# A change to a kernel

A Trainium2 kernel in raw Bass. Each change is traced through the code before it is run; then its result is given, and at the end why.

## The inputs

From the reference program:

~~~python
D_MODEL = 1024
BATCH = 1
SEQ = 512
DEPTH = 2
CHUNK = 64
N_MEM = 256
N_MIXERS = 4
EPS = 1e-6
ROPE_THETA = 10000.0
A_EXPAND = 128
A_HEADS = D_MODEL // A_EXPAND
A_KDIM = A_EXPAND
A_VDIM = D_MODEL // A_HEADS
A_WIDTH = A_HEADS * A_KDIM
B_KERNEL = 31
B_WIDTH = D_MODEL
C_HEAD_DIM = 64
C_Q_HEADS = D_MODEL // C_HEAD_DIM
C_GROUP = 8
C_KV_HEADS = C_Q_HEADS // C_GROUP
C_WINDOW = 128
C_WINDOW_CHUNKS = C_WINDOW // CHUNK
C_Q_WIDTH = C_Q_HEADS * C_HEAD_DIM
C_KV_WIDTH = C_KV_HEADS * C_HEAD_DIM
D_HEAD_DIM = 64
D_HEADS = D_MODEL // D_HEAD_DIM
D_WIDTH = D_HEADS * D_HEAD_DIM
D_QBLOCK = 128
X_HEADS = 4
X_HEAD_DIM = 128
X_WIDTH = X_HEADS * X_HEAD_DIM
MIX_WIDTH = D_MODEL
OUT_IN = MIX_WIDTH + X_WIDTH
A_IN = 4 * A_WIDTH + X_WIDTH
B_IN = 2 * B_WIDTH + X_WIDTH
C_IN = C_Q_WIDTH + 2 * C_KV_WIDTH + X_WIDTH
D_IN = 3 * D_WIDTH + D_HEADS + X_WIDTH
FFN_HIDDEN = -(-8 * D_MODEL // (3 * 256)) * 256
kernel_name = "hybrid_interleaved_streaming_trunk"
~~~

The reference program's inputs, by name, type and shape:

~~~text
x: float32 [1, 512, 1024]
mem: float32 [1, 256, 1024]
positions: int32 [1, 512]
norm_mix_g: float32 [2, 1024]
norm_ffn_g: float32 [2, 1024]
w_out: float32 [2, 1536, 1024]
xattn_w_kv: float32 [2, 1024, 1024]
ffn_w_gu: float32 [2, 1024, 5632]
ffn_w_down: float32 [2, 2816, 1024]
mem_norm_g: float32 [1024]
final_norm_g: float32 [1024]
a_w_in: float32 [1, 1024, 4608]
a_b_in: float32 [1, 4608]
a_lb_table: float32 [3, 1024]
a_onorm_g: float32 [1, 128]
b_w_in: float32 [1, 1024, 2560]
b_b_in: float32 [1, 2560]
b_dw_w: float32 [1, 31, 1024]
b_dw_b: float32 [1, 1024]
b_ln_g: float32 [1, 1024]
b_ln_b: float32 [1, 1024]
c_w_in: float32 [0, 1024, 1792]
c_b_in: float32 [0, 1792]
c_sinks: float32 [0, 16]
d_w_in: float32 [0, 1024, 3600]
d_b_in: float32 [0, 3600]
~~~

## The kernel

This version passes the check below. Parts that the changes do not touch are left out, as marked.

~~~python
from contextlib import ExitStack
import concourse.bass as bass
from concourse import mybir
F32 = mybir.dt.float32
F32R = mybir.dt.float32r
U32 = mybir.dt.uint32
ALU = mybir.AluOpType
ACT = mybir.ActivationFunctionType
AX_X = mybir.AxisListType.X
P = 128
EPS = 1e-6
CHUNK = 1024
def trunk(nc, x, mem, g_mix, g_ffn, w_out, w_kv, w_gu, w_down, g_mem, g_fin,
          a_w, a_b, a_lb, a_on, b_w, b_b, b_dw, b_dwb, b_lng, b_lnb, out):
    S, D = x.shape[1], x.shape[2]
    M = mem.shape[1]
    KT = D // P
    ST = S // P
    MT = M // P
    XH = 4
    XW = XH * P
    NH = D // P
    FH = w_down.shape[1]
    FT = FH // P
    MIXT = KT + XH
# ... lines 26 to 31 left out
    XSCALE = float(P) ** -0.5
# ... lines 33 to 42 left out
    sizes = [("kv0", 2 * XH), ("xq0", XH), ("val", 2 * GT), ("head", 3 * NH),
# ... lines 44 to 50 left out
    for name, n in (("kv0", XH), ("xq0", XH), ("head", 3 * NH), ("gu0", 2 * FT),
# ... lines 52 to 58 left out
    vec_rows, col, at = [], {}, 0
    for name, ap in (("mix0", g_mix[0]), ("mix1", g_mix[1]), ("ffn0", g_ffn[0]), ("ffn1", g_ffn[1]),
# ... lines 61 to 64 left out
        col[name] = at
# ... lines 66 to 69 left out
    for name, ap in (("b_b", b_b[0]), ("dwb", b_dwb[0]), ("lng", b_lng[0]), ("lnb", b_lnb[0])):
        n = ap.shape[0] // P
        vec_rows.append((1, at, ap.rearrange("(r c) -> r c", c=P), n))
        col[name] = base + at
# ... lines 74 to 81 left out
    col["dw"] = base
    NCOL = base + 2 * half
    with ExitStack() as ctx:
# ... lines 85 to 97 left out
        ones = place("ones", [P, P])
        at_mask = where[0]
        mask = place("mask", [P, MASKED, P])
        cst = place("cst", [P, NCOL])
        headc = place("headc", [P, 6, NH])
# ... lines 103 to 112 left out
        msq = place("msq", [P, S])
        sqsum = place("sqsum", [P, S])
        sq = place("sq", [P, 2, S])
        xgt = place("xgt", [P, 2, S])
        evt = place("evt", [P, 2, S])
        at_kv = where[0]
        KTs = [place("memK0", [P, XH, M])]
        VMs = [place("memV0", [P, MT, XW])]
        KTs.append(place("memK1", [P, XH, M], at=at_kv))
        VMs.append(place("memV1", [P, MT, XW], at=at_kv + 4 * XH * M))
# ... lines 123 to 126 left out
        mixH = place("mixH", [P, MIXT, S], F32R)
        mixL = place("mixL", [P, MIXT, S], F32R)
        at_val = where[0]
        val = place("val", [P, ST, D])
# ... lines 131 to 142 left out
        vbias = place("vbias", [P, D], at=at_tail)
        xq = place("xq", [P, XH, S], at=at_heads)
        prob = place("prob", [P, ST, M], at=at_heads + 4 * XH * S)
        probT = place("probT", [P, MT, S], at=at_heads + 4 * XH * S + 4 * ST * M)
        memH = place("memH", [P, KT, M], F32R, at=arena)
        memL = place("memL", [P, KT, M], F32R, at=arena + 4 * KT * M)
        mrow = place("mrow", [P, MT, D], at=arena + 8 * KT * M)
        xrow = place("xrow", [P, ST, D], at=arena + 8 * KT * M + 4 * MT * D)
        vrow = place("vrow", [P, 4, P], at=arena + 8 * KT * M + 4 * MT * D + 4 * ST * D)
        msc = place("msc", [P, MT, D], at=at_val)
        y = place("y", [P, KT, S], at=at_val)
        PU = PAD + S + 2
# ... lines 155 to 158 left out
        mu = place("mu", [P, S], at=at_tail + 12 * PU + 4 * S)
        NTE, NTL = max(pe_taps[:-1]), pe_taps[-1]
        ysum = mu
        y2 = place("y2", [P, S], at=at_mask)
        rsd = place("rsd", [P, S], at=at_mask)
        mid = place("mid", [P, S], at=at_mask + 4 * S)
# ... lines 165 to 173 left out
        orow = place("orow", [P, ST, D], at=at_val)
        yT = place("yT", [P, KT, S], at=at_xg)
        assert max(where[0], arena + 8 * FT * S) <= nc.sbuf_usable_end, (where, nc.sbuf_usable_end)
        ps = ctx.enter_context(nc.psum_tensor("ps", [P, 8, 512], F32))
        landed = [sem("landed0"), sem("landed1")]
        hi_ready = sem("hi_ready")
        lo_ready = sem("lo_ready")
# ... lines 181 to 200 left out
        pt_done, pt_ready, xo_done, xo_hi, xo_lo = (sem("pt_done"), sem("pt_ready"), sem("xo_done"),
                                                    sem("xo_hi"), sem("xo_lo"))
# ... lines 203 to 210 left out
        mix_lo = sem("mix_lo")
        mix_hi = sem("mix_hi")
# ... lines 213 to 218 left out
        c_sum = sem("c_sum")
        c_mid_pe, c_mid = sem("c_mid_pe"), sem("c_mid")
        c_cent, c_sq, c_sqs = sem("c_cent"), sem("c_sq"), sem("c_sqs")
        c_mu, c_var, c_less = sem("c_mu"), sem("c_var"), sem("c_less")
        c_act, c_norm = sem("c_act"), sem("c_norm")
        f_y, f_tr, f_row, f_row2, s_out = sem("f_y"), sem("f_tr"), sem("f_row"), sem("f_row2"), sem("s_out")
        block = ctx.enter_context(nc.Block())
        HEADS_LOOP = (NH - 2) // 2
        def square_slot(k):
            return (sq if k % 4 < 2 else xgt)[:, k % 2, :]
        def tap_bank(r):
            return 5 if r == KT - 1 else 2 + r % 2
        def turn_bank(layer, h):
            return 6 if layer and h == XH - 1 else 4
# ... lines 233 to 235 left out
        def _(sp):
            def fetch(n, source, shape):
# ... lines 238 to 240 left out
                if not (isinstance(num, int) and num < 2):
                    sp.wait_ge(lo_ready, num - 1)
# ... lines 243 to 245 left out
            def rows(w, k0, c0):
                return w.rearrange("(k p) c -> p k c", p=P)[:, bass.ds(k0, 2), c0:c0 + 512]
            sp.dma_start(mrow[:, :, :], mem[0].rearrange("(t p) d -> p t d", p=P)).then_inc(s_mem, 16)
            for c in range(2 * XH):
# ... lines 250 to 254 left out
                if n == 1:
                    for t in range(ST):
                        sp.dma_start(xrow[:, t, :], x[0, t * P:(t + 1) * P, :]).then_inc(s_x, 16)
                    sp.dma_start(vbias[:, :], a_b[0:1, 2 * D:3 * D].partition_broadcast(P)[:, 0, :]).then_inc(s_vb, 16)
            for layer in range(2):
                if layer == 0:
                    n = first["xq0"]
                    for c in range(XH):
                        fetch((n + c, c % 2), columns(a_w[0], 4 * D + c * P), P)
                    n = first["val"]
                    for c in range(2 * GT):
                        fetch((n + c, c % 2), rows(a_w[0], 2 * (c % GT), 2 * D + 512 * (c // GT)), 512)
                    n = first["head"]
                    with sp.Fori(0, NH // 2) as i:
                        for h in range(2):
                            for j, kind in enumerate((1, 0, 3)):
                                c = 3 * h + j
                                fetch((n + c + i * 6, c % 2), columns(a_w[0], kind * D + h * P + i * (2 * P)), P)
                else:
                    for r in range(KT):
                        for pos, kind, c in rounds[r]:
# ... lines 276 to 280 left out
                            else:
                                fetch((n, n % 2), columns(b_w[0], {"gate": D, "value": 0, "q": 2 * D}[kind] + c * P), P)
# ... lines 283 to 305 left out
        def _(pool):
            step = [0]
            def link(ins):
                step[0] += 1
                ins.then_inc(s_pool, 1)
                pool.wait_ge(s_pool, step[0])
            link(nc.gpsimd.memset(ident[:, :], 1.0))
            link(nc.gpsimd.affine_select(out=ident[:, :], in_=ident[:, :], compare_op=ALU.is_equal, fill=0.0,
                                         base=0, pattern=[[-1, P]], channel_multiplier=1))
            nc.gpsimd.memset(ones[:, :], 1.0).then_inc(s_const, 1)
            link(nc.gpsimd.memset(mask[:, :, :], 0.0))
            link(nc.gpsimd.tensor_copy(mask[:, 0, :], ident[:, :]))
            for lv in range(1, MASKED):
# ... lines 319 to 321 left out
                link(nc.gpsimd.memset(odd, 1.0))
                link(nc.gpsimd.affine_select(out=odd, in_=odd, compare_op=ALU.is_ge, fill=0.0, base=0,
                                             pattern=[[-2 * L, nb], [0, L]], channel_multiplier=1))
                link(nc.gpsimd.affine_select(out=odd, in_=odd, compare_op=ALU.is_ge, fill=0.0, base=L - 1,
                                             pattern=[[2 * L, nb], [0, L]], channel_multiplier=-1))
            nc.gpsimd.memset(small[:, 127:128], 0.0).then_inc(s_const, 1)
            def sum_squares(norm, k0, k1):
                for k in range(max(k0, 1), k1):
# ... lines 330 to 332 left out
                    nc.gpsimd.tensor_tensor(sqsum[:, :], sqsum[:, :], sq[:, k % 2, :], ALU.add).then_inc(sq_sum, 1)
            def lo(base, i=0, k=0):
                num, half, par = at_chunk(base, i, k)
                pool.wait_ge(hi_ready, num + 1)
                nc.gpsimd.tensor_tensor(wL[:, par, :], raw[:, par, :], wH[:, par, :].bitcast(F32),
                                        ALU.subtract).then_inc(lo_ready, 1)
# ... lines 339 to 343 left out
            pool.wait_ge(lo_ready, n + 2)
            with pool.Fori(0, 3 * NH // 2) as i:
                lo(n + 2, i, 2)
                lo(n + 3, i, 2)
            sum_squares(1, 0, KT)
            sum_squares(2, 0, KT)
            for m in range(0, KT, KT // 2):
                pool.wait_ge(m_hi, KT + m + KT // 2)
                nc.gpsimd.tensor_tensor(memL[:, m:m + KT // 2, :], memN[:, m:m + KT // 2, :],
                                        memH[:, m:m + KT // 2, :].bitcast(F32), ALU.subtract).then_inc(m_lo, KT // 2)
            nc.gpsimd.memset(upad[:, 0:PAD], 0.0)
            nc.gpsimd.memset(upad[:, PAD + S:PU], 0.0).then_inc(s_zero, 1)
            pool.wait_ge(lo_ready, first["mix1"] + 2)
            pool.wait_ge(c_dw, 1)
            def sum_tile(k):
                pool.wait_ge(c_y, k + 1)
                if k > 1:
                    pool.wait_ge(c_sum, k - 1)
                nc.gpsimd.tensor_tensor(ysum[:, :], (y[:, 0, :] if k == 1 else ysum[:, :]), y[:, k, :],
                                        ALU.add).then_inc(c_sum, 1)
            def centre_tile(k):
                pool.wait_ge(c_mid, 1)
                pool.wait_ge(c_sum, k)
                nc.gpsimd.tensor_tensor(y[:, k, :], y[:, k, :], mid[:, :], ALU.subtract).then_inc(c_cent, 1)
            def square_sum(k):
                pool.wait_ge(c_sq, k + 1)
                if k > 1:
                    pool.wait_ge(c_sqs, k - 1)
                nc.gpsimd.tensor_tensor(sqsum[:, :], (square_slot(0) if k == 1 else sqsum[:, :]), square_slot(k),
                                        ALU.add).then_inc(c_sqs, 1)
            def diagonals(r):
# ... lines 375 to 378 left out
                for dg, weights, at in ((dH, cst, col["dw"]), (dL, dwl, 0)):
                    w = weights[:, at:at + TAPS * KT].rearrange("p (t k) -> p t k", k=KT)[:, TAPS - n:, r:r + 1]
                    ins = nc.gpsimd.tensor_tensor(dg[:, 0:n, :], ident[:, :].unsqueeze(1).broadcast_to([P, n, P]),
                                                  w.broadcast_to([P, n, P]), ALU.mult)
                ins.then_inc(c_diag, 1)
            diagonals(0)
            for r in range(KT):
                for pos, kind, c in rounds[r]:
                    lo(first["mix1"] + pos + 2)
# ... lines 388 to 399 left out
                nc.gpsimd.tensor_tensor(upL[:, :], upad[:, :], upH[:, :].bitcast(F32), ALU.subtract).then_inc(c_ulo, 1)
# ... lines 401 to 409 left out
        def _(act):
            def hi(base, i=0, k=0):
# ... lines 412 to 417 left out
                nc.scalar.activation(wH[:, par, :], raw[:, par, :], ACT.Copy).then_inc(hi_ready, 1)
            def prep(norm, k):
                done = KT * norm + k
                if norm < 4:
                    act.wait_ge(xg_ready, done + 1)
                    nc.scalar.activation(xgH[:, k, :], xgt[:, k % 2, :], ACT.Copy).then_inc(xg_hi, 1)
# ... lines 424 to 430 left out
                nc.scalar.activation(sqsum[:, :] if k == 0 else sq[:, k % 2, :], xT[:, k, :],
                                     ACT.Square).then_inc(sq_ready, 1)
            def root(norm):
# ... lines 434 to 439 left out
                nc.scalar.activation(rinv[:, :], msq[:, :], ACT.Sqrt).then_inc(r_ready, 1)
            def attn_exp(layer, h):
# ... lines 442 to 445 left out
                for t in range(ST):
                    ins = nc.scalar.activation(prob[:, t, :], ps[:, 6 + t // 2, (t % 2) * M:(t % 2 + 1) * M], ACT.Exp,
                                               bias=small[:, 80 + t:81 + t], scale=XSCALE,
                                               accum_out=small[:, 84 + t:85 + t])
                ins.then_inc(p_exp, 1)
                if layer:
                    act.wait_ge(p_inv, h + 1)
                    for t in range(ST):
                        ins = nc.scalar.activation(prob[:, t, :], prob[:, t, :], ACT.Copy, scale=small[:, 92 + t:93 + t])
                    ins.then_inc(p_norm, 1)
            def attn_pt(layer, h):
                a = XH * layer + h
                act.wait_ge(pt_done, a + 1)
                if a:
                    act.wait_ge(xo_done, a)
                nc.scalar.activation(probT[:, :, :], ps[:, turn_bank(layer, h):turn_bank(layer, h) + MT, :], ACT.Copy).then_inc(pt_ready, 1)
# ... lines 462 to 468 stand in the diff
            for t in range(MT):
                nc.scalar.activation(msc[:, t, :], mrow[:, t, :], ACT.Square,
                                     accum_out=small[:, t:t + 1]).then_inc(m_ss, 1)
            hi(0)
            hi(1)
            act.wait_ge(m_ms, 1)
            nc.scalar.activation(small[:, 4:4 + MT], small[:, 2:2 + MT], ACT.Sqrt).then_inc(m_inv, 1)
            for k in range(KT):
                act.wait_ge(m_g, k + 1)
                nc.scalar.activation(memH[:, k, :], memN[:, k, :], ACT.Copy).then_inc(m_hi, 1)
            act.wait_ge(lbc, 3 + NLB)
            nc.scalar.activation(small[:, 16:16 + NLB * NH], small[:, 16:16 + NLB * NH], ACT.Exp).then_inc(lbe, 1)
# ... lines 481 to 483 left out
            for layer in range(2):
                if layer == 0:
                    n = first["xq0"]
                    for c in range(XH):
# ... lines 488 to 491 left out
                        b = col["a_b"] + 4 * KT + c
                        nc.scalar.activation(xq[:, c, :], evt[:, c % 2, :], ACT.Identity, bias=cst[:, b:b + 1]).then_inc(xq_ready, 1)
# ... lines 494 to 505 left out
                    def head(b, i=0, k=0):
# ... lines 507 to 509 left out
                        for j, (func, dst, c) in enumerate(((ACT.Sigmoid, fb, 1), (ACT.Silu, qb, 0), (ACT.Silu, gb, 3))):
# ... lines 511 to 513 left out
                            if b >= 2 and j == 2:
                                act.wait_ge(mix_lo, h - 1)
# ... lines 516 to 518 left out
                            nc.scalar.activation(dst[:, q, :], evt[:, (b + j) % 2, :], func,
                                                 bias=hc[:, q, c:c + 1]).then_inc(h_act, 1)
# ... lines 521 to 525 left out
                else:
                    def query_bias(c):
                        act.wait_ge(q_free, c + 1)
                        b = col["b_b"] + 2 * KT + c
                        nc.scalar.activation(xq[:, c, :], xgt[:, c % 2, :], ACT.Identity, bias=cst[:, b:b + 1]).then_inc(xq_ready, 1)
                    def square(k):
                        act.wait_ge(c_cent, k + 1)
                        if k >= 4:
                            act.wait_ge(c_sqs, max(k - 4, 1))
                        nc.scalar.activation(square_slot(k), y[:, k, :], ACT.Square).then_inc(c_sq, 1)
                    for r in range(KT):
                        for pos, kind, c in rounds[r]:
# ... lines 538 to 540 left out
                            if kind == "K":
                                act.wait_ge(chunk_done, first["mix1"] + pos + 1)
                                nc.scalar.activation(KTs[1][:, c, :], ps[:, 6, 0:M], ACT.Copy).then_inc(k_free, 1)
                            if kind == "V" and c == XH - 1:
                                act.wait_ge(chunk_done, first["mix1"] + pos + 1)
                                nc.scalar.activation(VMs[1][:, :, :], ps[:, 4:4 + MT, :], ACT.Copy).then_inc(kv_done, 1)
                            if kind == "value":
# ... lines 548 to 552 left out
                                b = col["b_b"] + KT + r
                                nc.scalar.activation(gate[:, :], evt[:, 0, :], ACT.Sigmoid, bias=cst[:, b:b + 1]).then_inc(c_sig, 1)
                                if 1 <= r <= XH:
                                    query_bias(r - 1)
                                act.wait_ge(c_u, r + 1)
                                if r:
                                    act.wait_ge(c_pe, r)
                                nc.scalar.activation(upH[:, :], upad[:, :], ACT.Copy).then_inc(c_uhi, 1)
                                if r > XH:
                                    attn_out(1, r - XH - 1)
                                if r >= XH:
                                    attn_exp(1, r - XH)
                                if r == XH:
                                    act.wait_ge(c_mid_pe, 1)
# ... lines 567 to 572 stand in the diff
                    if layer == 0 and c == 0:
# ... lines 574 to 596 stand in the diff
                    j = b + i
                    hi(first[f"gu{layer}"] + 2 * b + 2, i, 2)
                    if b == 0:
                        root(2 * layer + 1)
                    act.wait_ge(tile_free, tile0[f"gu{layer}"] + 2 * j + 1)
                    if b or layer:
                        act.wait_ge(act_step, 2 * (FT * layer + j) - 1)
                    nc.scalar.activation(xgt[:, 0, :], evt[:, 0, :], ACT.Silu).then_inc(silu_ready, 1)
                    hi(first[f"gu{layer}"] + 2 * b + 3, i, 2)
                ffn(0, 0)
                with act.Fori(0, FT - 1) as i:
                    ffn(1, i)
# ... lines 609 to 627 left out
                if layer == 0:
                    for m in range(0, KT, KT // 2):
                        nc.scalar.activation(memH[:, m:m + KT // 2, :], memN[:, m:m + KT // 2, :],
                                             ACT.Copy).then_inc(m_hi, KT // 2)
            root(4)
            act.wait_ge(r_ready, 5)
            for t in range(ST):
                act.wait_ge(f_tr, KT)
                nc.scalar.activation(orow[:, t, GT * P:].rearrange("p (k c) -> p k c", c=P), ps[:, GT:KT, t * P:(t + 1) * P],
                                     ACT.Copy, scale=small[:, 68 + t:69 + t]).then_inc(f_row2, 1)
        @block.vector
        def _(dve):
            V = nc.vector
            own = [0]
            def link(ins):
                own[0] += 1
                ins.then_inc(lbc, 1)
                dve.wait_ge(lbc, own[0])
            def lo(base, i=0, k=0):
                num, half, par = at_chunk(base, i, k)
                if isinstance(num, int) and num >= NCH:
                    return
                dve.wait_ge(hi_ready, num + 1)
                V.tensor_tensor(wL[:, par, :], raw[:, par, :], wH[:, par, :].bitcast(F32),
                                ALU.subtract).then_inc(lo_ready, 1)
            def gain(norm, k):
                done = KT * norm + k
                if norm == 4:
                    dve.wait_ge(x_upd, done + 1)
                    V.tensor_scalar(yT[:, k, :], xT[:, k, :], cst[:, col["fin"] + k:col["fin"] + k + 1], None,
                                    ALU.mult).then_inc(f_y, 1)
# ... lines 659 to 664 left out
                V.tensor_scalar(xgt[:, k % 2, :], xT[:, k, :], cst[:, col[name] + k:col[name] + k + 1], None,
                                ALU.mult).then_inc(xg_ready, 1)
            def gain_lo(norm, k):
# ... lines 668 to 670 left out
                V.tensor_tensor(xgL[:, k, :], xgt[:, k % 2, :], xgH[:, k, :].bitcast(F32),
                                ALU.subtract).then_inc(xg_lo, 1)
# ... lines 673 to 679 left out
            def mean_square(norm):
                dve.wait_ge(stat_done, norm + 1)
                if norm in (0, 4):
                    link(V.tensor_scalar(small[:, 64:64 + ST], ps[:, 7 if norm else 3, 0:ST], 1.0 / D, EPS, ALU.mult, ALU.add))
# ... lines 684 to 687 left out
                link(V.tensor_scalar(msq[:, :], ps[:, 4 if norm == 2 else 2, :], 1.0 / D, EPS, ALU.mult, ALU.add))
                V.reciprocal(msq[:, :], msq[:, :]).then_inc(ms_ready, 1)
            def scaled(par):
                return V.tensor_tensor(evt[:, par, :], ps[:, par, :], rinv[:, :], ALU.mult)
            def attn_max(layer, h):
                a = XH * layer + h
                dve.wait_ge(sc_done, a + 1)
                link(V.reduce_max(small[:, 88:88 + ST], ps[:, 6:8, :].rearrange("p b (t m) -> p (b t) m", m=M), AX_X))
                V.tensor_scalar(small[:, 80:80 + ST], small[:, 88:88 + ST], -XSCALE, None,
                                ALU.mult).then_inc(mx_ready, 1)
            def attn_norm(layer, h):
                a = XH * layer + h
                dve.wait_ge(p_exp, a + 1)
                if layer:
                    V.reciprocal(small[:, 92:92 + ST], small[:, 84:84 + ST]).then_inc(p_inv, 1)
                    return
                link(V.reciprocal(small[:, 92:92 + ST], small[:, 84:84 + ST]))
                V.tensor_tensor(prob[:, :, :], prob[:, :, :],
                                small[:, 92:92 + ST].unsqueeze(2).broadcast_to([P, ST, M]),
                                ALU.mult).then_inc(p_norm, 1)
# ... lines 708 to 714 stand in the diff
            V.reciprocal(small[:, 2:2 + MT], small[:, 2:2 + MT]).then_inc(m_ms, 1)
            dve.wait_ge(s_tr, 1)
            V.tensor_copy(cst[:, :], ps[:, 3, 0:NCOL]).then_inc(s_cst, 1)
            dve.wait_ge(m_inv, 1)
            for t in range(MT):
                V.tensor_scalar(mrow[:, t, :], mrow[:, t, :], small[:, 4 + t:5 + t], None, ALU.mult).then_inc(m_row, 1)
            lo(0)
            lo(1)
            dve.wait_ge(s_cst, 1)
            for k in range(KT):
                dve.wait_ge(m_tr, k + 1)
                V.tensor_scalar(memN[:, k, :], ps[:, 4 + k % 4, 0:M], cst[:, col["mem"] + k:col["mem"] + k + 1],
                                None, ALU.mult).then_inc(m_g, 1)
                dve.wait_ge(m_hi, k + 1)
                V.tensor_tensor(memL[:, k, :], memN[:, k, :], memH[:, k, :].bitcast(F32),
                                ALU.subtract).then_inc(m_lo, 1)
            table = [cst[:, col[f"lb{r}"]:col[f"lb{r}"] + NH] for r in range(NLB)]
            shifted = small[:, 16:16 + NLB * NH].rearrange("p (r h) -> p r h", h=NH)
            top = small[:, 8:8 + NH]
            link(V.tensor_tensor(top, table[0], table[1], ALU.max))
            link(V.tensor_tensor(top, top, table[2], ALU.max))
            for r in range(NLB):
                link(V.tensor_tensor(shifted[:, r, :], table[r], top, ALU.subtract))
            dve.wait_ge(lbe, 1)
            link(V.tensor_tensor(top, shifted[:, 0, :], shifted[:, 1, :], ALU.add))
            link(V.tensor_tensor(top, top, shifted[:, 2, :], ALU.add))
            link(V.reciprocal(top, top))
            link(V.tensor_tensor(headc[:, 4, :], shifted[:, 0, :], top, ALU.mult))
            link(V.tensor_scalar(headc[:, 5, :], headc[:, 4, :], -1.0, 1.0, ALU.mult, ALU.add))
            link(V.tensor_copy(headc[:, 0:4, :], cst[:, col["a_b"]:col["a_b"] + 4 * NH].rearrange("p (k h) -> p k h", h=NH)))
            link(V.tensor_copy(dwh[:, :], cst[:, col["dw"]:col["dw"] + TAPS * KT]))
            V.tensor_tensor(dwl[:, :], cst[:, col["dw"]:col["dw"] + TAPS * KT], dwh[:, :].bitcast(F32), ALU.subtract).then_inc(c_dw, 1)
            for c in range(2 * XH):
                n = first["kv0"] + c
                lo(n + 2)
# ... lines 750 to 752 left out
                elif c == 2 * XH - 1:
                    V.tensor_copy(VMs[0][:, :, :], ps[:, 4:4 + MT, :]).then_inc(kv_done, 1)
# ... lines 755 to 758 left out
            for layer in range(2):
                if layer == 0:
                    n = first["xq0"]
                    for c in range(XH):
                        lo(n + c + 2)
# ... lines 764 to 772 left out
                    for h in range(XH):
                        attn_max(0, h)
                        attn_norm(0, h)
                        lo(n + 2 * h + 2)
                        lo(n + 2 * h + 3)
                        c = 2 * h + 1
                        if c % GT == GT - 1:
                            dve.wait_ge(chunk_done, n + c + 1)
                            for t in range(ST):
                                V.scalar_tensor_tensor(out=val[:, t, 512 * (c // GT):512 * (c // GT + 1)], in0=ps[:, t, :],
                                                       scalar=small[:, 68 + t:69 + t],
                                                       in1=vbias[:, 512 * (c // GT):512 * (c // GT + 1)],
                                                       op0=ALU.mult, op1=ALU.add).then_inc(v_done, 1)
                        attn_lo(0, h)
# ... lines 787 to 789 left out
                    def level(lv, h, q):
# ... lines 791 to 796 left out
                        if lv == 0:
                            V.tensor_tensor(A, A, fb[:, q, :], ALU.mult).then_inc(lv_ready, 1)
                        elif lv <= 8:
# ... lines 800 to 804 left out
                            V.tensor_tensor(Ao, Ao, T[:, :, 0:1].broadcast_to([P, nb, L]), ALU.mult)
                            ins = V.tensor_tensor(Be, Be, T[:, :, 1:2].broadcast_to([P, nb, L]), ALU.mult)
                            if lv <= 7:
                                ins = V.tensor_tensor(sums(lv), T[:, :, 0], T[:, :, 1], ALU.mult)
# ... lines 809 to 819 left out
                    def out_ms(h):
                        dve.wait_ge(o_stat, h + 1)
                        V.tensor_scalar(oinv[:, :], ps[:, 5, :], 1.0 / P, EPS, ALU.mult, ALU.add).then_inc(o_step, 1)
                        dve.wait_ge(o_step, 4 * h + 1)
                        V.reciprocal(oinv[:, :], oinv[:, :]).then_inc(o_ms, 1)
                    def out_split(h, q):
                        dve.wait_ge(o_inv, h + 1)
                        V.tensor_tensor(mixt[:, :], ps[:, 4, :], oinv[:, :], ALU.mult).then_inc(o_step, 1)
                        dve.wait_ge(o_step, 4 * h + 2)
                        V.scalar_tensor_tensor(out=mixt[:, :], in0=mixt[:, :], scalar=cst[:, col["a_on"]:col["a_on"] + 1],
                                               in1=gb[:, q, :], op0=ALU.mult, op1=ALU.mult).then_inc(o_step, 1)
                        dve.wait_ge(o_step, 4 * h + 3)
                        V.tensor_scalar(mixH[:, bass.ds(h, 1), :], mixt[:, :].unsqueeze(1), 1.0, None, ALU.mult).then_inc(o_step, 1)
                        dve.wait_ge(o_step, 4 * h + 4)
                        V.tensor_tensor(mixL[:, bass.ds(h, 1), :], mixt[:, :].unsqueeze(1),
                                        mixH[:, bass.ds(h, 1), :].bitcast(F32), ALU.subtract).then_inc(mix_lo, 1)
                    def head(b, i=0, k=0):
# ... lines 837 to 839 left out
                        V.tensor_scalar(hc[:, q, :].unsqueeze(2), headc[:, :, bass.ds(h, 1)], 1.0, None, ALU.mult).then_inc(hc_ready, 1)
# ... lines 841 to 858 left out
                        V.tensor_scalar(vh[:, q, :, :], val[:, :, bass.ds(h * P, P)], 1.0, None, ALU.mult).then_inc(k_ready, 1)
                    def forget(h, q):
                        dve.wait_ge(hc_ready, h + 1)
                        dve.wait_ge(h_act, 3 * h + 1)
                        V.tensor_scalar(fb[:, q, :], fb[:, q, :], hc[:, q, 5:6], hc[:, q, 4:5], ALU.mult, ALU.add).then_inc(t_ready, 1)
                        dve.wait_ge(t_ready, h + 1)
                        V.tensor_scalar(kb[:, q, :], fb[:, q, :], -1.0, 1.0, ALU.mult, ALU.add)
# ... lines 866 to 870 left out
                else:
                    tapped = [0]
                    def taps(r, t0, t1):
                        for t in range(t0, t1):
                            w = cst[:, col["dw"] + t * KT + r:col["dw"] + t * KT + r + 1]
                            u = upad[:, t:t + S]
                            if t == 0:
                                b = col["dwb"] + r
                                ins = V.tensor_scalar(y[:, r, :], u, w, cst[:, b:b + 1], ALU.mult, ALU.add)
                            elif t == 1:
                                ins = V.tensor_scalar(y2[:, :], u, w, None, ALU.mult)
                            else:
                                dve.wait_ge(c_tap, tapped[0] - 1)
                                to = y2[:, :] if t % 2 else y[:, r, :]
                                ins = V.scalar_tensor_tensor(out=to, in0=u, scalar=w, in1=to, op0=ALU.mult, op1=ALU.add)
# ... lines 886 to 895 left out
                    for r in range(KT):
# ... lines 897 to 911 left out
                        b = col["b_b"] + r
                        V.scalar_tensor_tensor(out=upad[:, PAD:PAD + S], in0=evt[:, 1, :], scalar=cst[:, b:b + 1],
                                               in1=gate[:, :], op0=ALU.add, op1=ALU.mult).then_inc(c_u, 1)
# ... lines 915 to 919 left out
                        if r > XH:
                            attn_lo(1, r - XH - 1)
                        if r >= XH:
                            attn_norm(1, r - XH)
                        taps(r, 8, last)
                        dve.wait_ge(c_tap, tapped[0])
                        V.tensor_tensor(y[:, r, :], y[:, r, :], y2[:, :], ALU.add).then_inc(c_tap, 1)
                        tapped[0] += 1
                        for pos, kind, c in rounds[r]:
                            if kind == "q":
                                dve.wait_ge(chunk_done, first["mix1"] + pos + 1)
                                if c >= 2:
                                    dve.wait_ge(xq_ready, XH + c - 1)
# ... lines 933 to 938 stand in the diff
                    if layer == 0 and c < 3:
                        for lv in range(4 * c, min(4 * c + 4, LV)):
                            level(lv, NH - 1, (NH - 1) % 2)
                            if lv == 0:
                                out_ms(NH - 2)
                            if lv == 2:
                                out_split(NH - 2, NH % 2)
# ... lines 946 to 954 stand in the diff
                        dve.wait_ge(c_sum, KT - 2)
# ... lines 956 to 994 stand in the diff
                        renew(2 * layer + 1, ks)
                def ffn(b, i):
                    j = b + i
                    m = FT * layer + j
                    lo(first[f"gu{layer}"] + 2 * b + 2, i, 2)
                    if b == 0:
                        mean_square(2 * layer + 1)
                        dve.wait_ge(r_ready, 2 * layer + 2)
                        if layer == 0:
                            dve.wait_ge(h_act, 3 * NH)
                        else:
                            dve.wait_ge(mix_hi, KT)
# ... lines 1007 to 1010 left out
                    lo(first[f"gu{layer}"] + 2 * b + 3, i, 2)
# ... lines 1012 to 1015 left out
                    V.tensor_tensor(xgt[:, 1, :], evt[:, 1, :], xgt[:, 0, :], ALU.mult).then_inc(act_step, 1)
                    dve.wait_ge(act_step, 2 * m + 1)
                    V.tensor_scalar(actH[:, bass.ds(j, 1), :], xgt[:, 1, :].unsqueeze(1), 1.0, None, ALU.mult).then_inc(act_step, 1)
                    dve.wait_ge(act_step, 2 * m + 2)
                    V.tensor_tensor(actL[:, bass.ds(j, 1), :], xgt[:, 1, :].unsqueeze(1), actH[:, bass.ds(j, 1), :].bitcast(F32),
                                    ALU.subtract).then_inc(act_lo, 1)
# ... lines 1022 to 1028 left out
                with dve.Fori(0, (pairs - 1) // 2) as i:
                    lo(n + 2, i, 2)
                    lo(n + 3, i, 2)
                lo(n + pairs - 1 + 2)
                dve.wait_ge(chunk_done, n + pairs)
                renew(norm, (0, 1))
                lo(n + pairs + 2)
                renew(norm, (2, 3))
                with dve.Fori(0, (pairs - 3) // 2) as i:
                    lo(n + pairs + 1 + 2, i, 2)
                    lo(n + pairs + 2 + 2, i, 2)
                lo(n + 2 * pairs)
                lo(n + 2 * pairs + 1)
# ... lines 1042 to 1045 left out
            for t in range(ST):
                V.tensor_scalar(orow[:, t, 0:GT * P].rearrange("p (k c) -> p k c", c=P), ps[:, 0:GT, t * P:(t + 1) * P],
                                small[:, 68 + t:69 + t], None, ALU.mult).then_inc(f_row, 1)
        @block.tensor
        def _(pe):
            mm = nc.tensor.matmul
            def exact(out_ap, left, right, start, stop):
                mm(out_ap, left[0], right[0], start=start, stop=False)
                mm(out_ap, left[0], right[1], start=False, stop=False)
                return mm(out_ap, left[1], right[0], start=False, stop=stop)
            def tile_chunk(base, number, i=0, k=0, other=None, width=S, between=None, ready=None, bank=None):
# ... lines 1057 to 1061 left out
                pe.wait_ge(lo_ready, num + 1)
# ... lines 1063 to 1072 left out
            def group_chunk(base, bank, acts, start, stop, i=0, k=0, between=None):
                num, half, par = at_chunk(base, i, k)
                pe.wait_ge(lo_ready, num + 1)
# ... lines 1076 to 1085 left out
            def stat(norm):
                pe.wait_ge(sq_sum, (KT - 1) * (norm + 1))
                if norm in (0, 4):
                    for t in range(ST):
                        ins = mm(ps[:, 7 if norm else 3, t:t + 1], sqsum[:, t * P:(t + 1) * P], ones[:, 0:1], start=True, stop=True)
# ... lines 1091 to 1093 left out
                mm(ps[:, 4 if norm == 2 else 2, :], ones[:, :], sqsum[:, :], start=True, stop=True).then_inc(stat_done, 1)
# ... lines 1095 to 1098 left out
            def attn_scores(layer, h):
# ... lines 1100 to 1103 left out
                for t in range(ST):
                    ins = mm(ps[:, 6 + t // 2, (t % 2) * M:(t % 2 + 1) * M], xq[:, h, t * P:(t + 1) * P], KTs[layer][:, h, :],
                             start=True, stop=True)
                ins.then_inc(sc_done, 1)
            def attn_turn(layer, h):
                a = XH * layer + h
                pe.wait_ge(p_norm, a + 1)
                if a:
                    pe.wait_ge(xo_lo, a)
                for m in range(MT):
                    for t in range(ST):
                        ins = nc.tensor.transpose(ps[:, turn_bank(layer, h) + m, t * P:(t + 1) * P], prob[:, t, m * P:(m + 1) * P], ident[:, :])
                ins.then_inc(pt_done, 1)
            def attn_values(layer, h):
# ... lines 1118 to 1124 stand in the diff
                pe.wait_ge(c_ulo, r + 1)
                if r >= 2:
                    pe.wait_ge(c_y, r - 1)
                dH, dL = diags[2 if r == KT - 1 else r % 2]
                for i in range(pe_taps[r]):
                    t = TAPS - pe_taps[r] + i
                    ins = exact(ps[:, tap_bank(r), :], (dH[:, i, :], dL[:, i, :]), (upH[:, t:t + S], upL[:, t:t + S]),
                                i == 0, i == pe_taps[r] - 1)
                ins.then_inc(c_pe, 1)
            pe.wait_ge(s_const, 1)
            pe.wait_ge(s_rows, 16 * len(vec_rows))
# ... lines 1136 to 1140 left out
            pe.wait_ge(m_row, MT)
            for k in range(KT):
                if k >= 4:
                    pe.wait_ge(m_g, k - 3)
                for t in range(MT):
# ... lines 1146 to 1148 left out
            def memory_values(num, c):
                pe.wait_ge(lo_ready, num + 1)
                par = num % 2
                for kk in range(2):
                    k = 2 * c + kk
                    w = slice(kk * 512, (kk + 1) * 512)
                    for t in range(MT):
# ... lines 1156 to 1173 left out
            for layer in range(2):
# ... lines 1175 to 1180 left out
                if layer == 0:
# ... lines 1182 to 1185 left out
                    for c in range(2 * GT):
# ... lines 1187 to 1192 left out
                        pe.wait_ge(lo_ready, n + c + 1)
# ... lines 1194 to 1206 left out
                    def level(lv, h, q, first_head):
# ... lines 1208 to 1216 left out
                        if lv < MASKED:
                            for b in range(ST):
                                f = slice(b * P, (b + 1) * P)
                                ins = mm(bank[:, f], B[:, f], A[:, f], start=True, stop=True)
                        elif lv == MASKED:
                            for b in range(2):
                                ins = mm(bank[:, b * P:(b + 1) * P], B[:, 2 * b * P:(2 * b + 1) * P],
                                         A[:, (2 * b + 1) * P:(2 * b + 2) * P], start=True, stop=True)
                        else:
                            for b in range(2):
                                ins = mm(bank[:, 2 * b * P:2 * (b + 1) * P], B[:, b * P:(b + 1) * P], A[:, 2 * P:4 * P],
                                         start=True, stop=True)
                        ins.then_inc(lv_done, 1)
                    def head_values(h, q, first_head):
                        pe.wait_ge(lv_taken, (h + 1) * LV)
                        if not first_head:
                            pe.wait_ge(mix_lo, h)
                        for t in range(ST):
                            ins = mm(ps[:, 4, t * P:S], vh[:, q, t, :], att[:, t, t * P:S], start=(t == 0), stop=(t == ST - 1))
                        ins.then_inc(o_done, 1)
                    def head_stat(h, first_head):
# ... lines 1238 to 1240 left out
                        mm(ps[:, 5, :], ones[:, :], osq[:, :], start=True, stop=True).then_inc(o_stat, 1)
# ... lines 1242 to 1258 left out
                else:
                    pe.wait_ge(tile_free, tile0["mix1"])
                    for r in range(KT):
# ... lines 1262 to 1293 left out
                        if r == XH:
                            pe.wait_ge(c_sum, MID - 1)
                            mm(ps[:, 5, :], ones[:, :], ysum[:, :], start=True, stop=True).then_inc(c_mid_pe, 1)
                    tile_taps(KT - 1)
                    pe.wait_ge(c_y, KT - 1)
                n = first[f"out{layer}"]
                NG = MIXT // 2
                pe.wait_ge(tile_free, tile0[f"gu{layer}"])
                for c, (g, kp) in enumerate(out_order[layer]):
                    if kp >= KT // 2 and (layer, c) != (1, 1):
                        pe.wait_ge(xo_lo, XH * layer + 2 * (kp - KT // 2) + 2)
                    beside = None
                    if layer == 0 and c < 3:
                        beside = lambda p: places(4 * c + p, NH, NH)
# ... lines 1308 to 1319 stand in the diff
                            pe.wait_ge(mix_lo, NH * layer + 2 * kp + kk + 1)
                        return mixH[:, 2 * kp + kk, :], mixL[:, 2 * kp + kk, :]
                    group_chunk(n + c, GT * g, mixed,
                                c % NG == 0, c % NG == NG - 1, between=beside)
                n = first[f"gu{layer}"]
                t0 = tile0[f"gu{layer}"]
                tile_chunk(n, t0, ready=2 * layer + 1)
                stat(2 * layer + 1)
                tile_chunk(n + 1, t0 + 1)
                with pe.Fori(0, FT - 1) as i:
                    tile_chunk(n + 2, t0 + 2 + 2 * i, i, 2)
# ... lines 1331 to 1380 left out
~~~

## The check

Each version is built for the chip and then run in the instruction-level simulator with its race detector on. The run must end, and the outputs must be finite and agree with the reference within bounds. A version can fail by a data race, a semaphore race, a deadlock, NaN or inf, wrong values, a read of memory that it has not written, or a refusal by the build. The simulator fills memory that was never written with NaN and refuses most reads of bytes that still belong to an earlier tile.

## Change 1, to the kernel above

~~~diff
--- before.py
+++ after.py
@@ -462,7 +462,7 @@
             def attn_out(layer, h):
                 a = XH * layer + h
                 act.wait_ge(xo_done, a + 1)
-                nc.scalar.activation(mixH[:, KT + h, :], ps[:, 4, :], ACT.Copy).then_inc(xo_hi, 1)
+                nc.scalar.activation(mixH[:, KT + h, :], ps[:, turn_bank(layer, h), :], ACT.Copy).then_inc(xo_hi, 1)
             for group, row, rows, n in vec_rows:
                 act.dma_start(vrow[row:row + n, group, :], rows).then_inc(s_rows, 16)
             act.wait_ge(s_mem, 16)
@@ -567,6 +567,16 @@
                                     nc.scalar.activation(mid[:, :], ps[:, 5, :], ACT.Copy, scale=1.0 / (MID * P)).then_inc(c_mid, 1)
                                 for k in centre[r]:
                                     square(k)
+                def swish(k0, k1):
+                    for k in range(k0, k1):
+                        act.wait_ge(c_norm, k + 2)
+                        if k >= 2:
+                            act.wait_ge(mix_lo, NH + k - 1)
+                        nc.scalar.activation(evt[:, k % 2, :], xgt[:, k % 2, :], ACT.Silu,
+                                             scale=cst[:, col["lng"] + k:col["lng"] + k + 1],
+                                             bias=cst[:, col["lnb"] + k:col["lnb"] + k + 1]).then_inc(c_act, 1)
+                        act.wait_ge(c_act, k + 2)
+                        nc.scalar.activation(mixH[:, k, :], evt[:, k % 2, :], ACT.Copy).then_inc(mix_hi, 1)
                 n = first[f"out{layer}"]
                 NG = MIXT // 2
                 for c in range(2 * NG):
@@ -574,23 +584,20 @@
                         head_out(NH - 2)
                     if layer == 0 and c == 3:
                         head_out(NH - 1)
+                    if layer == 1 and c == 0:
+                        square(KT - 1)
+                    if layer == 1 and c == 1:
+                        swish(0, 2)
                     hi(n + c + 2)
                     if layer == 1 and c == 0:
                         attn_pt(1, XH - 1)
                         attn_out(1, XH - 1)
-                        square(KT - 1)
                         act.wait_ge(c_norm, 1)
                         nc.scalar.activation(rsd[:, :], msq[:, :], ACT.Sqrt).then_inc(c_act, 1)
-                    if layer == 1 and 1 <= c <= 3:
-                        for k in {1: range(0, 6), 2: range(6, 8), 3: range(0)}[c]:
-                            act.wait_ge(c_norm, k + 2)
-                            if k >= 2:
-                                act.wait_ge(mix_lo, NH + k - 1)
-                            nc.scalar.activation(evt[:, k % 2, :], xgt[:, k % 2, :], ACT.Silu,
-                                                 scale=cst[:, col["lng"] + k:col["lng"] + k + 1],
-                                                 bias=cst[:, col["lnb"] + k:col["lnb"] + k + 1]).then_inc(c_act, 1)
-                            act.wait_ge(c_act, k + 2)
-                            nc.scalar.activation(mixH[:, k, :], evt[:, k % 2, :], ACT.Copy).then_inc(mix_hi, 1)
+                    if layer == 1 and c == 1:
+                        swish(2, 6)
+                    if layer == 1 and c == 2:
+                        swish(6, KT)
                     for k in {NG - 1: (0, 1), NG: (2, 3), 2 * NG - 1: range(GT, KT)}.get(c, ()):
                         prep(2 * layer + 1, k)
                 def ffn(b, i):
@@ -708,7 +715,7 @@
             def attn_lo(layer, h):
                 a = XH * layer + h
                 dve.wait_ge(xo_hi, a + 1)
-                V.tensor_tensor(mixL[:, KT + h, :], ps[:, 4, :], mixH[:, KT + h, :].bitcast(F32),
+                V.tensor_tensor(mixL[:, KT + h, :], ps[:, turn_bank(layer, h), :], mixH[:, KT + h, :].bitcast(F32),
                                 ALU.subtract).then_inc(xo_lo, 1)
             dve.wait_ge(m_ss, MT)
             link(V.tensor_scalar(small[:, 2:2 + MT], small[:, 0:MT], 1.0 / D, EPS, ALU.mult, ALU.add))
@@ -933,6 +940,20 @@
                                 V.tensor_tensor(xgt[:, c % 2, :], ps[:, 7, :], rinv[:, :], ALU.mult).then_inc(q_free, 1)
                 def less(k):
                     V.tensor_tensor(y[:, k, :], y[:, k, :], mu[:, :], ALU.subtract).then_inc(c_less, 1)
+                def mixed_lo(k):
+                    dve.wait_ge(mix_hi, k + 1)
+                    V.tensor_tensor(mixL[:, k, :], evt[:, k % 2, :], mixH[:, k, :].bitcast(F32),
+                                    ALU.subtract).then_inc(mix_lo, 1)
+                def normed(k0, k1):
+                    for k in range(k0, k1):
+                        if k >= 2:
+                            dve.wait_ge(c_act, k)
+                        dve.wait_ge(c_less, k + 1)
+                        V.tensor_tensor(xgt[:, k % 2, :], y[:, k, :], rsd[:, :], ALU.mult).then_inc(c_norm, 1)
+                        if k + 3 < KT:
+                            less(k + 3)
+                        if k >= 1:
+                            mixed_lo(k - 1)
                 n = first[f"out{layer}"]
                 NG = MIXT // 2
                 for c in range(2 * NG):
@@ -946,9 +967,6 @@
                     if layer == 0 and c == 3:
                         out_ms(NH - 1)
                         out_split(NH - 1, (NH - 1) % 2)
-                    if c == 0:
-                        dve.wait_ge(lo_ready, n + c + 2)
-                    lo(n + c + 2)
                     if layer == 1 and c == 0:
                         add_taps(KT - 1)
                         dve.wait_ge(c_y, KT)
@@ -956,39 +974,33 @@
                         V.tensor_tensor(ysum[:, :], ysum[:, :], y[:, KT - 1, :], ALU.add).then_inc(c_sum, 1)
                         dve.wait_ge(c_sum, KT - 1)
                         V.tensor_tensor(y[:, KT - 1, :], y[:, KT - 1, :], mid[:, :], ALU.subtract).then_inc(c_cent, 1)
-                        attn_lo(1, XH - 1)
                         dve.wait_ge(c_sq, KT)
                         dve.wait_ge(c_sqs, KT - 2)
                         V.tensor_tensor(sqsum[:, :], sqsum[:, :], square_slot(KT - 1), ALU.add).then_inc(c_sqs, 1)
                         dve.wait_ge(c_mu, 1)
-                        link(V.scalar_tensor_tensor(out=mu[:, :], in0=ps[:, 6, :], scalar=1.0 / D, in1=mid[:, :],
+                        link(V.scalar_tensor_tensor(out=mu[:, :], in0=ps[:, 5, :], scalar=1.0 / D, in1=mid[:, :],
                                                     op0=ALU.mult, op1=ALU.subtract))
                         link(V.tensor_tensor(msq[:, :], mu[:, :], mu[:, :], ALU.mult))
                         dve.wait_ge(c_var, 1)
-                        link(V.scalar_tensor_tensor(out=msq[:, :], in0=ps[:, 7, :], scalar=1.0 / D, in1=msq[:, :],
+                        link(V.scalar_tensor_tensor(out=msq[:, :], in0=ps[:, 4, :], scalar=1.0 / D, in1=msq[:, :],
                                                     op0=ALU.mult, op1=ALU.subtract))
                         link(V.tensor_scalar(msq[:, :], msq[:, :], 0.0, EPS, ALU.max, ALU.add))
                         V.reciprocal(msq[:, :], msq[:, :]).then_inc(c_norm, 1)
-                        for k in range(3):
-                            less(k)
+                        less(0)
+                        attn_lo(1, XH - 1)
                     if layer == 1 and c == 1:
+                        less(1)
+                        less(2)
                         dve.wait_ge(c_act, 1)
-                    if layer == 1 and 1 <= c <= 2:
-                        for k in {1: range(0, 6), 2: range(6, 8)}[c]:
-                            if k >= 2:
-                                dve.wait_ge(c_act, k)
-                            dve.wait_ge(c_less, k + 1)
-                            V.tensor_tensor(xgt[:, k % 2, :], y[:, k, :], rsd[:, :], ALU.mult).then_inc(c_norm, 1)
-                            if k + 3 < KT:
-                                less(k + 3)
-                            if k >= 1:
-                                dve.wait_ge(mix_hi, k)
-                                V.tensor_tensor(mixL[:, k - 1, :], evt[:, (k - 1) % 2, :], mixH[:, k - 1, :].bitcast(F32),
-                                                ALU.subtract).then_inc(mix_lo, 1)
-                        if c == 2:
-                            dve.wait_ge(mix_hi, KT)
-                            V.tensor_tensor(mixL[:, KT - 1, :], evt[:, (KT - 1) % 2, :], mixH[:, KT - 1, :].bitcast(F32),
-                                            ALU.subtract).then_inc(mix_lo, 1)
+                        normed(0, 2)
+                    if c == 0:
+                        dve.wait_ge(lo_ready, n + c + 2)
+                    lo(n + c + 2)
+                    if layer == 1 and c == 1:
+                        normed(2, 6)
+                    if layer == 1 and c == 2:
+                        normed(6, KT)
+                        mixed_lo(KT - 1)
                     ks = {NG - 1: (0, 1), NG: (2, 3), 2 * NG - 1: tuple(range(GT, KT))}.get(c)
                     if ks:
                         dve.wait_ge(chunk_done, n + c + 1 if c != NG else n + NG)
@@ -1118,7 +1130,7 @@
                 a = XH * layer + h
                 pe.wait_ge(pt_ready, a + 1)
                 for m in range(MT):
-                    ins = mm(ps[:, 4, :], VMs[layer][:, m, h * P:(h + 1) * P], probT[:, m, :], start=(m == 0), stop=(m == MT - 1))
+                    ins = mm(ps[:, turn_bank(layer, h), :], VMs[layer][:, m, h * P:(h + 1) * P], probT[:, m, :], start=(m == 0), stop=(m == MT - 1))
                 ins.then_inc(xo_done, 1)
             def tile_taps(r):
                 pe.wait_ge(c_diag, r + 1)
@@ -1308,12 +1320,12 @@
                     if layer == 0 and c == 3:
                         beside = lambda p: head_stat(NH - 1, False) if p == 0 else None
                     if layer == 1 and c == 1:
+                        pe.wait_ge(c_sum, KT - 1)
+                        mm(ps[:, 5, :], ones[:, :], ysum[:, :], start=True, stop=True).then_inc(c_mu, 1)
                         attn_turn(1, XH - 1)
+                        pe.wait_ge(c_sqs, KT - 1)
+                        mm(ps[:, 4, :], ones[:, :], sqsum[:, :], start=True, stop=True).then_inc(c_var, 1)
                         attn_values(1, XH - 1)
-                        pe.wait_ge(c_sum, KT - 1)
-                        mm(ps[:, 6, :], ones[:, :], ysum[:, :], start=True, stop=True).then_inc(c_mu, 1)
-                        pe.wait_ge(c_sqs, KT - 1)
-                        mm(ps[:, 7, :], ones[:, :], sqsum[:, :], start=True, stop=True).then_inc(c_var, 1)
                         pe.wait_ge(xo_lo, 2 * XH)
                     def mixed(kk):
                         if kp < KT // 2:
~~~

### Trace

**Step 1, the hunks in order.**
- ACT `attn_out`: reads `turn_bank(layer, h)` instead of bank 4. Only (1, 3) changes, to bank 6.
- ACT: new `swish(k0, k1)`, using `evt`, `xgt`, `mixH`, `c_norm`, `mix_lo`, `c_act`, `mix_hi`.
- ACT out loop: `square(KT - 1)` moves ahead of `hi(n + 2)`. `swish(0, 2)` moves ahead of `hi(n + 3)`.
- DVE `attn_lo`: same bank change.
- DVE: `mixed_lo` and `normed` are factored out.
- DVE out loop: the wait on `lo_ready` and `lo(n + c + 2)` move behind the layer-1 statistics. Mean is read from bank 5 and variance from bank 4. `attn_lo(1, 3)` moves to the end of c = 0, and `less(1)`, `less(2)` move to c = 1.
- PE `attn_values`: writes `turn_bank`.
- PE c = 1: mean sum into bank 5 first, then turn, variance into bank 4, then values.

Sizes: KT = NH = 8, XH = 4, GT = 4, NG = 6.

**Step 2, bank 5.** Does the mean matmul overwrite the taps of tile 7, since `tap_bank(7)` is 5? DVE reads them in `add_taps(KT - 1)`, then runs `dve.wait_ge(c_y, KT)` and adds to `ysum`, which makes `c_sum` 7. PE waits `c_sum, KT - 1`. The read is therefore finished first. The earlier `mid` read of bank 5 lies before tap 7.

**Step 3, banks 4, 6 and 7.** Bank 4 last held head 2's output (a = 6), read by ACT and by `attn_lo(1, 2)`, which makes `xo_lo` 7. `attn_turn(1, 3)` waits `xo_lo, 7` on the same queue before the variance matmul. Transposes of head 3 fill banks 6 and 7. `attn_values` waits `pt_ready, 8`, so ACT has read both before bank 6 is overwritten. `attn_lo` waits `xo_hi, 8`, so the two reads of bank 6 do not overlap. The later out group on banks 4 to 7 comes behind `xo_lo` 8 and the `mix_lo` waits, which follow DVE's reads of banks 4 and 5. The bank changes hold.

**Step 4, is there a cycle at c = 0 and 1?** ACT: `square(7)` needs `c_cent` 8, now produced without `lo(n + 2)`. Then come `hi(n + 2)`, `attn_pt`, `attn_out`, and Sqrt after `c_norm` 1. PE: `c_sum` 7, turn, `c_sqs` 7, `pt_ready` 8, `xo_lo` 8. DVE: `c_sq` 8, `c_mu`, `c_var`, `c_norm` 1, `less(0)`, then `xo_hi` 8 and `lo(n + 2)`. Each wait has its producer earlier in this order. At c = 1, `normed(0, 2)` brings `c_norm` to 3 and `mixed_lo(0)` needs `mix_hi` 1, given by `swish(0, 2)` before `hi(n + 3)`. In `normed(2, 6)`, k = 5 reaches `c_norm` 7, and `swish` k = 5 needs `mix_lo` 12, given by `mixed_lo(3)`. At c = 2, k = 7 needs `c_norm` 9 and `mix_lo` 14, both reached. The printed waits close no cycle.

**Step 5, buffers.** Is `xgt[:, 0]` still square slot 6 when `normed` writes it? DVE waited `c_sqs, KT - 2`, so the Pool sum has read it. Slot 7 is read by DVE and its sum is then waited on through `c_var`. `less(k)` changes `y` only after `c_sq` 8, so the squares have read it. `rsd` follows `c_norm` 1, after the taps' use of the aliased `y2`.

**Step 6, the waits that moved behind DVE's statistics.** In the old order DVE ran `lo(n + 2)` first, containing `dve.wait_ge(hi_ready, num + 1)`. ACT issues `hi(n + 2)` only after every round, so after the waits of `square(0)` to `square(6)`. The old DVE increments of `c_sum` and `c_cent` therefore came after ACT had passed `act.wait_ge(c_cent, 7)` for `square(6)`. That edge is now gone. What replaces it?

`c_cent` has two incrementing engines: Pool in `centre_tile(k)`, k = 0 to 6, and DVE for tile 7. ACT's `square(6)` waits only for the count 7. If DVE's increment arrives while Pool has made six, the count is 7 and `square(6)` may read `y[:, 6, :]` before Pool subtracts `mid`.

**Step 7, does another wait order DVE behind Pool's centring of tile 6?** DVE's remaining printed waits are `c_y` 8, `c_sum` 6 and `c_sum` 7. `c_sum` 6 is made by `sum_tile(6)`. `centre_tile(6)` itself waits `c_sum, 6`, so it comes after that increment. `c_sum` 7 is DVE's own. `c_sq` 8 and `c_sqs` 6 are waited on only after DVE's `c_cent` increment.

Could the tap path order it? `add_taps(7)` depends on PE's `c_pe` 8, hence on Pool's `upL` of round 7 and on ACT's `upH` of round 7. On ACT, `for k in centre[r]: square(k)` stands after `upH` and after `attn_exp(1, 3)`. Its last DVE need is `p_inv` 8 from `attn_norm(1, 3)`, which precedes DVE's remaining round-7 taps. So ACT's wait for `square(6)`, if in round 7, is not ordered before DVE's increment.

On Pool, the placement of `sum_tile(6)` and `centre_tile(6)` is in lines left out. Only a placement ahead of `upL` of round 7 would restore the order. `sum_tile(6)` needs `c_y` 7, and PE issues tile 7's taps after its loop, so tile 6's taps fall late, in round 7.

**Step 8, the other shared counters.** On `c_sum`, DVE waits for all six Pool increments before its own. On `c_sqs` it likewise waits `KT - 2` first. On `lo_ready`, the `n + 2` wait still stands directly before `lo(n + 2)`. Of the shared counters that DVE raises at c = 0 of layer 1, only `c_cent` lacks such a wait.

**Step 9, forecast.** Banks, counts and progress hold. The fault expected first is on `c_cent`: the wait for 7 in `square(6)` can be met by Pool's seventh increment or by DVE's, now that the `hi_ready` wait no longer precedes DVE's. A racing read of `y[:, 6, :]` would be its consequence. The remaining doubt is the unseen Pool order in round 7.

Verdict before the run: it fails with a semaphore race (chance of passing: 27 in 100).

### Result

The version failed with a semaphore race.

~~~text
SemaphoreRace: DVE (I-3445) increments semaphore 180:c_cent from 7 to 8 and is not ordered after Activation (I-1642)'s wait for it >= 7, which can be met by Pool (I-820) (incremented it to 7) and also by this update: on hardware the wait may pass after either.
~~~

## Trying a fix

Steps 6 to 8 found this: DVE I-3445 raises c_cent from 7 to 8, unordered with Activation I-1642's wait for 7 and Pool I-820's counted increment. DVE must first wait for Pool's seven increments; that restores the order without moving `lo` back.

~~~diff
--- before.py
+++ after.py
@@ -974,4 +974,5 @@
                         V.tensor_tensor(ysum[:, :], ysum[:, :], y[:, KT - 1, :], ALU.add).then_inc(c_sum, 1)
                         dve.wait_ge(c_sum, KT - 1)
+                        dve.wait_ge(c_cent, KT - 1)
                         V.tensor_tensor(y[:, KT - 1, :], y[:, KT - 1, :], mid[:, :], ALU.subtract).then_inc(c_cent, 1)
                         dve.wait_ge(c_sq, KT)
~~~

DVE's increment becomes ordered after all seven increments that `square(6)` counts, so it cannot replace one of them. Counts and buffers stay unchanged. `square(7)` already needs all eight increments before DVE can pass `c_sq`, so the new wait likely adds no cycle. It would deadlock only if Pool's unseen path to `centre_tile(6)` needed DVE's eighth increment. Another ordering once supplied by the moved `hi_ready` wait may still surface. Chance of passing: 77 in 100.

The patched version passed the check.

The run confirms that ordering DVE behind Pool's seven increments removes the race and leaves no deadlock; the patched version was not run on a chip. "DVE must first wait for Pool's seven increments" is too strong: a wait ordered behind `square(6)`'s own wait would serve too. "Restores the order" means order behind Pool, not behind ACT's wait as before. The patch cures the fault and gives up any overlap of DVE's tile-7 centring with Pool's `centre_tile(6)`. No other printed place shows the slip.

## Why change 1 failed

An increment that a count wait did not include is safe when it is ordered after that wait, or after the increments that the wait counted. Before the change, `dve.wait_ge(hi_ready, num + 1)` inside `lo` gave the first order. In the simulated run Pool came first. If DVE's increment arrived at 6, `square(6)` could read `y[:, 6, :]` uncentred (not run). Pool's placement of `centre_tile(6)` is not printed, but the message shows that nothing orders DVE's increment behind ACT's wait or behind Pool's counted increments, so the early read is possible on a chip; how often it would happen was not tested.

The trace in hindsight. The forecast was right, by the true cause, which step 6 decided. One number in step 7 is false: "`p_inv` 8 from `attn_norm(1, 3)`". Only layer 1 increments `p_inv`, and ACT waits for `h + 1`, so the value is 4; the argument stands. Step 7's doubt about Pool's order in round 7 rested on left-out lines. The failing run settles that DVE's increment was not ordered after ACT's wait, nor safely behind Pool's counted ones; it does not show that DVE's came first. Step 3's later out-group banks rest on the left-out `out_order`; the patched version keeps those banks and passes. No second fault showed.

To carry over. When a change moves a block that contains a wait behind an increment of a semaphore raised by two engines, list what that wait ordered. Then check, for each waiter with a lower count, that the second engine still increments after that wait has passed or after the increments that it counts.
